# A change to a kernel

A Trainium2 kernel in Tile. Each change is traced through the code before it is run; then its result is given, and at the end why.

## The inputs

From the reference program:

~~~python
D_MODEL = 2048
BATCH = 1
SEQ = 256
DEPTH = 1
N_MEM = 256
RET_HEADS = 8
RET_QK_DIM = 128
RET_V_DIM = 256
D_RET_QK = RET_HEADS * RET_QK_DIM
D_RET_V = RET_HEADS * RET_V_DIM
RET_CHUNK = 128
RNN_WIDTH = D_MODEL
RNN_BLOCKS = 16
RNN_BLOCK = RNN_WIDTH // RNN_BLOCKS
RNN_CONV = 4
RG_C = 8.0
XA_HEADS = 4
XA_HEAD_DIM = D_MODEL // XA_HEADS
D_FF = 5632
FFN_CONV = 3
ROPE_BASE = 10000.0
NORM_EPS = 1e-6
GN_EPS = 1e-5
MAX_POS_OFFSET = 1024
kernel_name = "hybrid_retention_rglru_gated_merge"
~~~

The reference program's inputs, by name, type and shape:

~~~text
x: float32 [1, 256, 2048]
mem: float32 [1, 256, 2048]
positions: int32 [1, 256]
norm_mix_w: float32 [1, 2048]
w_in: float32 [1, 2048, 14336]
ret_gn_w: float32 [1, 2048]
rnn_conv_w: float32 [1, 4, 2048]
rnn_conv_b: float32 [1, 2048]
rg_w_a: float32 [1, 16, 128, 128]
rg_b_a: float32 [1, 2048]
rg_w_x: float32 [1, 16, 128, 128]
rg_b_x: float32 [1, 2048]
rg_lambda: float32 [1, 2048]
w_proj_ret: float32 [1, 2048, 2048]
w_proj_rnn: float32 [1, 2048, 2048]
w_mix_out: float32 [1, 2048, 2048]
norm_xa_w: float32 [1, 2048]
norm_mem_w: float32 [1, 2048]
xa_w_q: float32 [1, 2048, 2048]
xa_w_k: float32 [1, 2048, 2048]
xa_w_v: float32 [1, 2048, 2048]
xa_w_o: float32 [1, 2048, 2048]
norm_ffn_w: float32 [1, 2048]
ffn_w_up: float32 [1, 2048, 11264]
ffn_conv_w: float32 [1, 3, 11264]
ffn_conv_b: float32 [1, 11264]
ffn_w_down: float32 [1, 5632, 2048]
final_norm_w: float32 [2048]
~~~

## The kernel

This version passes the check below. Parts that the changes do not touch are left out, as marked.

~~~python
from contextlib import ExitStack, nullcontext
import numpy as np
import concourse.bass as bass
import concourse.tile as tile
from concourse import mybir
from concourse._compat import with_exitstack
F32 = mybir.dt.float32
F32R = mybir.dt.float32r
I32 = mybir.dt.int32
U16 = mybir.dt.uint16
AF = mybir.ActivationFunctionType
ALU = mybir.AluOpType
AX = mybir.AxisListType
P = 128
D = 2048
S = 256
NT = D // P
HEADS = 8
DK = 128
DV = 256
XH = 4
XD = D // XH
FF = 5632
NF = FF // P
BW = 512
KC = 4
KH = 2
RAW_BUFS = 3
PART_BUFS = 6
AHEAD = 2
WARM = 7
FREE = 300
RG_WAIT = 3
EPS = 1e-6
GN_EPS = 1e-5
FF_PARTS = [4, 4, 3]
EARLY = [2, 2, 4, 4, 4]
SEVEN = (2, 5)
SEVEN_O = (3, 5)
SEVEN_U = (4,)
SEVEN_V = (5,)
O_Q, O_K, O_V, O_G = 0, 1024, 2048, 4096
O_XR, O_YR, O_GA, O_GB = 6144, 8192, 10240, 12288
C_INVF, C_SIGN, C_DEC = 0, 1, 2
C_WIDTH = C_DEC + HEADS * S
def constants():
# ... lines 47 to 52 left out
    c[:, C_SIGN] = np.where(np.arange(P) < half, 1.0, -1.0)
    rel = np.arange(S, dtype=np.float64)[None, :] - np.arange(P, dtype=np.float64)[:, None]
    for h in range(HEADS):
        lg = np.log1p(-(2.0 ** (-5.0 - h)))
        dec = np.where(rel >= 0, np.exp(lg * np.maximum(rel, 0.0)), 0.0) * DK**-0.5
        c[:, C_DEC + h * S : C_DEC + (h + 1) * S] = dec
    return c
def both(w, c, seven=SEVEN, row=0, nk=NT, apart=BW):
    return w, row, nk, (c, c + apart, seven)
def weight_plan():
    plan = []
    for g in range(2):
        keys = [("w_in", 0, NT, c + g * BW) for c in (O_Q, O_K)]
        values = [("w_in", 0, NT, O_V + b * BW) for b in range(2)]
        plan += keys + [both("w_in", O_V + 1024, SEVEN_V)] if g else [keys[0], values[0], keys[1], values[1]]
        plan.append(both("w_in", O_G + g * 1024))
    for b in range(4):
        plan += [("w_in", 0, NT, c + b * BW) for c in (O_XR, O_YR)]
    plan += [("w_in", 0, NT, O_GB + b * BW) for b in range(2)] + [both("w_proj_rnn", 0)]
    plan += [both("w_in", O_GB + 1024), both("w_proj_rnn", 1024)]
    plan += [both(w, c + b * BW) for w, c in (("w_in", O_GA), ("w_proj_ret", 0)) for b in (0, 2)]
    plan += [("w_mix_out", 0, NT, b * BW) for b in range(4)]
    plan += [(w, 0, NT, b * BW) for b in range(4) for w in ("xa_w_k", "xa_w_q")]
    plan += [("xa_w_v", 0, NT, b * BW) for b in range(4)]
    plan += [both("xa_w_o", 0, SEVEN_O)] + [("xa_w_o", 0, NT, b * BW) for b in (2, 3)]
    for kind, *a in ff_plan():
        if kind == "down" and sum(a) < NF // 4:
            plan += [both("ffn_w_down", b * BW, SEVEN, a[0] * BW, 4 * a[1]) for b in (0, 2)]
        elif kind == "down":
            plan += [("ffn_w_down", a[0] * BW, 4 * a[1], b * BW) for b in range(4)]
        else:
            plan.append(both("ffn_w_up", a[0] * BW, SEVEN_U, apart=FF))
    return plan
def gate_up_at():
    return [w for w, *_ in weight_plan()].index("ffn_w_up")
def ff_plan():
    out, b0 = [], 0
    for nb_ in FF_PARTS:
        ups = [("up", b) for b in range(b0, b0 + nb_)]
        if b0:
            ups[1:1] = [("down",) + before]
        out += ups
        before = (b0, nb_)
        b0 += nb_
    return out + [("down",) + before]
def pieces(i, nk, c):
    sizes = EARLY if i < 2 else [KH] * (nk // KH) if isinstance(c, tuple) else [KC] * (nk // KC)
    return [(sum(sizes[:j]), n) for j, n in enumerate(sizes)]
def in_turn(products):
    return [c for o in products for c in o[:-1]] + [o[-1] for o in products]
def by_halves(products):
    return [c for part in (slice(0, 2), slice(2, 4)) for o in products for c in o[part]]
def weight_stream():
    out = [
        [(w, row + k * P, n, (*c[:2], k // KH in c[2]) if isinstance(c, tuple) else c) for k, n in pieces(i, nk, c)]
        for i, (w, row, nk, c) in enumerate(weight_plan())
    ]
    out[:2] = [[one for pair in zip(*out[:2]) for one in pair]]
    out[-4:-1] = [in_turn(out[-4:-1])]
    i = [c[0][0] for c in out].index("w_mix_out")
    out[i : i + 3] = [by_halves(out[i : i + 3])]
    return [one for chunks in out for one in chunks]
def chunk(inputs, name, row, n, c):
    if isinstance(c, tuple):
        a, b = (chunk(inputs, name, row, n, one) for one in c[:2])
        order = (b[:, 0], a[:, 0], b[:, 1], a[:, 1]) if c[2] else (a[:, 0], a[:, 1], b[:, 0], b[:, 1])
        return np.stack(order, axis=1)
    w = np.asarray(inputs[name])[0][row : row + n * P, c : c + BW].reshape(n, P, BW)
    return w.transpose(1, 0, 2)
def weights_in_order(inputs):
    out = [chunk(inputs, *one).reshape(-1) for one in weight_stream()[1:]]
    return np.concatenate(out)
@with_exitstack
def hybrid_layer(
    ctx: ExitStack,
    tc: tile.TileContext,
    x: bass.AP,
    mem: bass.AP,
    positions: bass.AP,
    rg_w_a: bass.AP,
    rg_w_x: bass.AP,
    final_norm_w: bass.AP,
    wall: bass.AP,
    consts: bass.AP,
    head: bass.AP,
    x_t: bass.AP,
    mem_t: bass.AP,
    by_feature: bass.AP,
    out: bass.AP,
):
    nc = tc.nc
    act, dve, pe, pool, sp = nc.scalar, nc.vector, nc.tensor, nc.gpsimd, nc.sync
    cp = ctx.enter_context(tc.tile_pool(name="cp", bufs=1))
    wp = ctx.enter_context(tc.tile_pool(name="wp", bufs=2))
    bp = ctx.enter_context(tc.tile_pool(name="bp", bufs=29))
    tp = ctx.enter_context(tc.tile_pool(name="tp", bufs=10))
    sp_ = ctx.enter_context(tc.tile_pool(name="sp", bufs=2))
    pm = ctx.enter_context(tc.tile_pool(name="pm", bufs=3, space=bass.MemoryType.PSUM))
    px = ctx.enter_context(tc.tile_pool(name="px", bufs=2, space=bass.MemoryType.PSUM))
    count = [0]
    def nm(s):
        count[0] += 1
        return f"{s}_{count[0]}"
    def big(shape, dt=F32, s="b"):
        return bp.tile(shape, dt, tag="big", name=nm(s))
    def tmp(s="t"):
        return tp.tile([P, 2, S], F32, tag="tmp", name=nm(s))
    def acc():
        return pm.tile([P, 2, BW], F32, tag="acc", name=nm("acc"))
    def small(shape=(P, 2, S)):
        return px.tile(list(shape), F32, tag="sm", name=nm("sm"))
    def load_rows(src, c, cs=slice(0, BW), t=None):
        if t is None:
            t = big([P, 2, BW], s="nat")
        rows = src[0].rearrange("(t p) d -> p t d", p=P)
        sp.dma_start(out=t[:, :, cs], in_=rows[:, :, c * BW + cs.start : c * BW + cs.stop])
        return t
    def load(out, in_, pin):
        i = sp.dma_start(out=out, in_=in_)
        if pin:
            tc.keep_in_program_order(i)
    def load_half(src, i):
        t = big([P, 2 * BW], s="nat")
        load(t, src[0, i // 2 * P : (i // 2 + 1) * P, i % 2 * 2 * BW : (i % 2 + 1) * 2 * BW], src is x)
        return t
    NF2 = 2 * NF
    pa = cp.tile([P, P], F32, name="pa")
    pb = cp.tile([P, 80], F32, name="pb")
    pf = cp.tile([P, 4, NF2], F32, name="pf")
    cid = cp.tile([P, C_DEC], F32, name="cid")
    invf = cid[:, C_INVF : C_INVF + 1]
    sign = cid[:, C_SIGN : C_SIGN + 1]
    ones = cp.tile([P, P], F32, name="ones")
    dve.memset(ones, 1.0)
    mhalf = cp.tile([P, 8], F32, name="mhalf")
    dve.memset(mhalf, -0.5)
    early = sp_.tile([P, 1], F32, tag="pt3", bufs=2, name="early")
    act.activation(early, ones[:, 0:1], AF.Identity, scale=ones[:, 1:2])
    warm = px.tile([P, 2, S], F32, tag="sm", name="warm")
    for _ in range(WARM):
        pe.matmul(warm[:, 0, 0:P], ones, ones, start=True, stop=True)
    def mm(*a, **k):
        tc.keep_in_program_order(pe.matmul(*a, **k))
    plan = weight_plan()
    stream = weight_stream()
    ahead, taken, gemms = [], [0], [0]
    xin = []
    def load_x(n):
        while len(xin) < n:
            xin.append(load_half(x, len(xin)))
    at, scale0, split = [0], [], []
    landed = []
    def behind_of(t, by):
        tc.keep_in_program_order(pool.tensor_copy(t[:, 0, 0:1], by))
    behind = []
    in_order = {sum(len(pieces(i, a[2], a[3])) for i, a in enumerate(plan[: gate_up_at()])) + 5}
    def prefetch(n):
        while len(ahead) < n and taken[0] < len(stream):
            i = taken[0]
            name, row, nk, c = stream[i]
            taken[0] += 1
            if i == 0:
                both = wp.tile([P, KC, BW], F32, tag="raw", bufs=RAW_BUFS, name=nm("raw"))
                flat = both.rearrange("p k n -> p (k n)")[:, 0 : NT + KH * (S + BW)]
                cut = NT + S + BW
                for cs in (slice(0, cut), slice(cut, NT + KH * (S + BW))):
                    load(flat[:, cs], head[:, cs], True)
                both = flat[:, NT:].rearrange("p (k n) -> p k n", k=KH)
                scale0.append(flat[:, 0:NT])
                landed.append(flat[:, 0:1])
                raw = both[:, :, S:]
                xs.raw.append(both[:, :, 0:S])
            else:
                if isinstance(c, tuple):
                    nk *= 2
                size = nk * P * BW
                src = wall[at[0] : at[0] + size].rearrange("(p k n) -> p k n", p=P, k=nk)
                at[0] += size
            if i == 0:
                pass
            elif i < 4:
                raw = big([P, KH, BW], s="raw")
                if i == 1:
                    landed.append(raw[:, 0, 0:1])
# ... lines 237 to 239 left out
            else:
                raw = wp.tile([P, KC, BW], F32, tag="raw", bufs=RAW_BUFS, name=nm("raw"))
            k2 = row // (KH * P)
            early = i < 2 * len(EARLY)
            own = early and i % 2 == 0
            cuts = () if i == 0 else range(0, nk + 1, KH) if i < 6 else (0, nk)
            if own:
                xs.load(k2 + 1)
# ... lines 248 to 278 left out
    def weight_parts(src, pieces_=None):
        n = src.shape[1]
        hi, lo = (wp.tile([P, KH, BW], F32R, tag=a, bufs=PART_BUFS, name=nm(a)) for a in ("hi", "lo"))
        for cs in pieces_ or (slice(0, n),):
            act.copy(hi[:, cs], src[:, cs])
            dve.tensor_tensor(out=lo[:, cs], in0=src[:, cs], in1=hi[:, cs].bitcast(F32), op=ALU.subtract)
        return [(hi[:, i, :], lo[:, i, :]) for i in range(n)]
    def split_first(src):
        hi, lo = (wp.tile([P, KH, BW], F32R, tag=a, bufs=PART_BUFS, name=nm(a)) for a in ("hi", "lo"))
        for i, copy in enumerate((dve.tensor_copy, act.copy)):
            copy(hi[:, i : i + 1], src[:, i : i + 1])
            with tc.issue_after(split[i]):
                dve.tensor_tensor(
                    out=lo[:, i : i + 1], in0=src[:, i : i + 1], in1=hi[:, i : i + 1].bitcast(F32), op=ALU.subtract
                )
        return [(hi[:, i, :], lo[:, i, :]) for i in range(KH)]
    def seven_parts(raw):
        b12, b11, b22, b21 = (raw[:, i, :] for i in range(4))
        p1, p3 = weight_parts(raw[:, 1:3])
        (p2,) = weight_parts(raw[:, 3:4])
        for o, a, b in ((b11, b12, b11), (b12, b12, b22), (b22, b11, b22), (b21, b22, b21)):
            dve.tensor_tensor(out=o, in0=a, in1=b, op=ALU.add)
        q3, q1 = weight_parts(raw[:, 0:2])
        q2, q4 = weight_parts(raw[:, 2:4])
        return [p1, p3, p2, q1, q3, q2, q4]
    pending, step = [], [0]
    def later(n, fn):
        pending.append((step[0] + n + 1, fn))
    def chunks(nk, w, row, c):
        i = gemms[0]
        assert plan[i] == (w, row, nk, c), (i, w, row, nk, c)
        gemms[0] += 1
        for k, n in pieces(i, nk, c):
            prefetch(1)
            (r_, c_), parts = ahead.pop(0)
            assert (r_, c_) == (row + k * P, (*c[:2], k // KH in c[2]) if isinstance(c, tuple) else c)
            prefetch(AHEAD)
            yield k, n, parts
# ... lines 317 to 321 left out
    def ended(steps):
        for a in steps:
            pass
        return a
    def products_n(o, sx, hi, lo, tt, start, stop):
        h = sx[:, tt * P : (tt + 1) * P]
        l = sx[:, S + tt * P : S + (tt + 1) * P]
        mm(o, h, hi, start=start, stop=False)
        mm(o, l, hi, start=False, stop=False)
        yield
        mm(o, h, lo, start=False, stop=stop)
        yield
    def steps_n(w, row, st, nk, col):
        a = acc()
        first = gemms[0] == 0
        for k0, n, parts in chunks(nk, w, row, col):
            def tile_(tt, kk):
                k = k0 + kk
                hi, lo = parts[kk]
                return products_n(a[:, tt, :], st[k // 2][:, k % 2, :], hi, lo, tt, k == 0, k == nk - 1)
            if first and k0 == 0:
                for kk in range(n):
                    for _ in zip(*(tile_(tt, kk) for tt in range(2))):
                        pass
            else:
                for tt in range(2):
                    for kk in range(n):
                        for _ in tile_(tt, kk):
                            pass
                    if tt == 0 and isinstance(st, Pairs):
                        st[min(NT, k0 + 3 * n) // 2 - 1]
            yield a
    def gemm_n(*args):
        return ended(steps_n(*args))
    token_sums = {}
    def sums_of(t, src=None, scale=None):
        if id(t) in token_sums:
            return token_sums[id(t)][1]
        if src is None:
            src = big([P, 2, S], s="g")
            dve.tensor_tensor(
                out=src, in0=t[:, :, 0:S].bitcast(F32), in1=t[:, :, S:BW].bitcast(F32), op=ALU.add
            )
        o = big([P, 2, 4, P], F32R, s="ts")
        s = tmp("tq").rearrange("p a (b n) -> p (a b) n", b=2)
        a = src.rearrange("p j (i n) -> p (j i) n", i=2)
        dve.tensor_tensor(out=s[:, 0:2], in0=a[:, 0:2], in1=a[:, 1::2], op=ALU.subtract)
        dve.tensor_tensor(out=s[:, 2], in0=s[:, 1], in1=a[:, 0], op=ALU.subtract)
        dve.tensor_tensor(out=s[:, 3], in0=a[:, 2], in1=s[:, 2], op=ALU.add)
        if scale is None:
            act.copy(o[:, 0], s)
            dve.tensor_tensor(out=o[:, 1], in0=s, in1=o[:, 0].bitcast(F32), op=ALU.subtract)
        else:
            act.mul(o[:, 0], s, scale)
            dve.scalar_tensor_tensor(
                out=o[:, 1], in0=s, scalar=scale, in1=o[:, 0].bitcast(F32), op0=ALU.mult, op1=ALU.subtract
            )
        token_sums[id(t)] = (t, o)
        return o
    def with_sums(out, seven, src, scale=None):
        t = split_pair(src, scale)
        if len(out) in seven:
            sums_of(t, src, scale)
        out.append(t)
    def steps_pair(w, row, st, nk, c1, c2, seven=SEVEN):
        last = max(seven)
        banks, begun = {}, set()
        banks["p2"], banks["p4"] = (lambda a: (a[:, 0, :], a[:, 1, :]))(acc())
        banks["x3"], banks["n"] = (small((P, BW)) for _ in range(2))
        def rows_of(name, left, right, end):
            o = banks[name]
            for i, (a, b) in enumerate(((0, 0), (1, 0), (0, 1))):
                mm(o, left[a], right[b], start=name not in begun, stop=end and i == 2, skip_group_check=True)
                begun.add(name)
        o1 = o2 = None
        for k0, n, parts in chunks(nk, w, row, (c1, c2, seven)):
            k2 = k0 // KH
            for i in seven:
                if k2 < i <= k2 + 3 and (not isinstance(st, list) or i < len(st)):
                    sums_of(st[i])
            t = st[k2]
            own = [
                [(t[:, j, i * P : (i + 1) * P], t[:, j, S + i * P : S + (i + 1) * P]) for j in range(2)]
                for i in range(2)
            ]
            if k2 in seven:
                if "p1" not in banks:
                    for a, b in (("p1", "p6"), ("p7", "x5")):
                        two = acc()
                        banks[a], banks[b] = two[:, 0, :], two[:, 1, :]
                ts = sums_of(t)
                s3, s1, s2, s4 = ((ts[:, 0, i, :], ts[:, 1, i, :]) for i in range(4))
                lefts = (own[0][0], s4, own[0][1], s1, s3, s2, own[1][1])
                for name, l, r in zip(("p1", "x3", "p2", "x5", "p7", "p6", "p4"), lefts, parts):
                    rows_of(name, l, r, k2 == last and name in ("p1", "x5", "p7", "p6"))
                if k2 == last:
                    o1, o2 = (big([P, 2, BW], s="o") for _ in range(2))
                    with tc.high_priority(FREE):
                        act.copy(o1[:, 0, :], banks["p1"])
                        for o, a, b, op in (
                            (o2[:, 0, :], o1[:, 0, :], banks["p6"], ALU.add),
                            (o1[:, 1, :], o2[:, 0, :], banks["p7"], ALU.add),
                            (o2[:, 1, :], banks["x5"], o1[:, 1, :], ALU.subtract),
                            (o2[:, 0, :], banks["x5"], o2[:, 0, :], ALU.subtract),
                        ):
                            dve.tensor_tensor(out=o, in0=a, in1=b, op=op)
            else:
                end = k0 + n == nk
                for b, names in enumerate((("p2", "p4"), ("x3", "n"))):
                    for tt, name in enumerate(names):
                        for j in range(KH):
                            rows_of(name, own[tt][j], parts[b * KH + j], end and j == KH - 1)
            yield o1, o2
        with tc.high_priority(FREE):
            for o, a in ((o1[:, 0, :], "p2"), (o1[:, 1, :], "p4"), (o2[:, 0, :], "x3"), (o2[:, 1, :], "n")):
                dve.tensor_tensor(out=o, in0=o, in1=banks[a], op=ALU.add)
    def pair(*args):
        return ended(steps_pair(*args))
    def product(o, l, r, start, stop):
        for i, (a, b) in enumerate(((l[0], r[0]), (l[0], r[1]), (l[1], r[0]))):
            mm(o, a, b, start=start and i == 0, stop=stop and i == 2, skip_group_check=True)
    def halves(t, j, cs=slice(0, S)):
        return t[:, j, cs], t[:, j, S + cs.start : S + cs.stop]
    def by_dma(rows, then, wait=1, pin=False):
        planes = big([P, 2, 2, BW], U16, s="pl")
        turned_ = big([P, 2, 4, S], U16, s="pt")
        words = rows.bitcast(U16).rearrange("p t (n h) -> p t h n", h=2)
        for tt in range(2):
            with tc.high_priority(FREE):
                act.copy(planes[:, tt], words[:, tt])
            turning = sp.dma_start_transpose(
                out=turned_.rearrange("p h f s -> p (h f) s")[:, :, tt * P : (tt + 1) * P],
                in_=planes[:, tt].rearrange("p h n -> p (h n)"),
            )
            if pin:
                behind.append(turning.ins)
        def join():
            f = big([P, 4, S], s="f")
            halves_ = f.bitcast(U16).rearrange("p f (s h) -> p h f s", h=2)
            for tt in range(2):
                cs = slice(tt * P, (tt + 1) * P)
                act.copy(halves_[:, :, :, cs], turned_[:, :, :, cs])
            then(f)
        later(wait, join)
    def turned_rows(a, r, then, wait=1, urgent=True):
        rows = big([P, 2, BW], s="rows")
        with tc.high_priority(FREE) if urgent else nullcontext():
            for tt in range(2):
                if r is None:
                    dve.tensor_copy(rows[:, tt, :], a[:, tt, :])
                else:
                    dve.tensor_scalar_mul(rows[:, tt, :], a[:, tt, :], r[:, tt : tt + 1])
        by_dma(rows, then, wait)
    def split_pair(src, scale=None):
        t = big([P, 2, BW], F32R, s="s")
        if scale is None:
            act.copy(t[:, :, 0:S], src)
            dve.tensor_tensor(out=t[:, :, S:BW], in0=src, in1=t[:, :, 0:S].bitcast(F32), op=ALU.subtract)
        else:
            act.mul(t[:, :, 0:S], src, scale)
            dve.scalar_tensor_tensor(
                out=t[:, :, S:BW], in0=src, scalar=scale, in1=t[:, :, 0:S].bitcast(F32),
                op0=ALU.mult, op1=ALU.subtract,
            )
        return t
    def split_rows(a, r):
        hi, lo = (big([P, 2, BW], F32R, s="v") for _ in range(2))
        for tt in range(2):
            c = r[:, tt : tt + 1]
            act.mul(hi[:, tt, :], a[:, tt, :], c)
            dve.scalar_tensor_tensor(
                out=lo[:, tt, :], in0=a[:, tt, :], scalar=c, in1=hi[:, tt, :].bitcast(F32),
                op0=ALU.mult, op1=ALU.subtract,
            )
        return hi, lo
    def split_cols(src, wcol):
        t = big([P, 2, BW], F32R, s="s")
        for j in range(2):
            act.activation(t[:, j, 0:S], src[:, j, :], AF.Identity, scale=wcol(j))
            low = dve.scalar_tensor_tensor(
                out=t[:, j, S:BW], in0=src[:, j, :], scalar=wcol(j), in1=t[:, j, 0:S].bitcast(F32),
                op0=ALU.mult, op1=ALU.subtract,
            )
            if len(split) < KH:
                split.append(low.ins)
        return t
    half_rs0 = cp.tile([P, 2], F32, name="half_rs0")
    def col(t, base):
        return lambda i: t[:, base + i : base + i + 1]
    p_cb = col(pa, 80)
    def p_mix(i):
        return (scale0[0] if i < KH else pa)[:, i : i + 1]
    def p_cw(i, t):
        return pa[:, 16 + i * 16 + t : 17 + i * 16 + t]
    p_xa, p_mem, p_ffn = (col(pb, b) for b in (32, 48, 64))
    def sum_squares(rows, ss, i):
        tc.keep_in_program_order(act.activation(rows, rows, AF.Square, accum_out=ss[:, i // 2, i % 2 : i % 2 + 1]))
    def sums():
        return sp_.tile([P, 2, 4], F32, tag="ss0", name=nm("ss"))
    def rstd_rows(ss):
        var = sp_.tile([P, 2], F32, tag="var", name=nm("var"))
        dve.tensor_reduce(out=var, in_=ss, axis=AX.X, op=ALU.add)
        return rsqrt_small(var, 2, 1.0 / D, EPS)
    ss0 = sums()[:, :, 0:2]
    def rsqrt_small(ap, n, scale, eps):
        v = sp_.tile([P, n], F32, tag="rv", bufs=4, name=nm("rv"))
        dve.tensor_scalar(out=v, in0=ap, scalar1=scale, scalar2=eps, op0=ALU.mult, op1=ALU.add)
        o = sp_.tile([P, n], F32, tag="ro", bufs=5, name=nm("ro"))
        pool.tensor_tensor(out=o, in0=v, in1=mhalf[:, 0:n], op=ALU.pow)
        return o
    class Pairs(list):
        def __init__(self, src, wcol, more):
            self.src, self.wcol, self.more, self.raw = src, wcol, more, []
        def load(self, n):
            while len(self.raw) < n:
                k2 = len(self.raw)
                many = 1 if k2 < 2 else 2
                t = big([P, 2 * many, S], s="xt")
                src = self.src[:, 2 * k2 : 2 * (k2 + many), :]
                if self is xs and k2 == 2:
                    behind_of(t, landed[1])
                load(t, src, self is xs)
                self.raw += [t[:, 2 * i : 2 * i + 2, :] for i in range(many)]
        def __getitem__(self, i):
            while len(self) <= i:
                k2 = len(self)
                self.load(min(NT // 2, k2 + self.more))
                self.append(split_cols(self.raw[k2], lambda j: self.wcol(2 * k2 + j)))
            return list.__getitem__(self, i)
    xs = Pairs(x_t, p_mix, 1)
# ... lines 552 to 558 left out
    rs0 = rstd_rows(ss0)
# ... lines 560 to 562 left out
    cos = cp.tile([P, S], F32, name="cos")
    sin = cp.tile([P, S], F32, name="sin")
    TWO_PI = 2.0 * np.pi
# ... lines 566 to 568 left out
    MAGIC = 12582912.0
# ... lines 570 to 583 left out
    q0 = ended(q_steps)
    later(0, tables)
    def rotated(q):
        cb = cos[:, None, :].to_broadcast([P, 2, S])
        ta, tb = tmp("ta"), tmp("tb")
        dve.tensor_tensor(out=ta, in0=q, in1=cb, op=ALU.mult)
        for lo_, hi_ in ((0, 64), (64, 128)):
            dve.tensor_tensor(
                out=tb[lo_:hi_], in0=q[64 - lo_ : 128 - lo_],
                in1=sin[64 - lo_ : 128 - lo_, None, :].to_broadcast([64, 2, S]), op=ALU.mult,
            )
        dve.tensor_add(ta, ta, tb)
        return split_pair(ta)
    ret, words = [], []
    def split_head(h):
        f = words[h // 2][:, 2 * (h % 2) : 2 * (h % 2) + 2, :]
        ret.append(split_cols(f, lambda j: half_gn[:, 2 * h + j : 2 * h + j + 1]))
        if h in SEVEN:
            sums_of(ret[h])
    def retain(g, qr, kr, vs, dec, gates):
        stats = sp_.tile([P, 8, 2], F32, tag="mv", name=nm("mv"))
        raws = []
        def scores(hh):
# ... lines 607 to 611 left out
            pr_ = tp.tile([P, 384], F32, tag="pret", bufs=2, name=nm("pret"))
            dve.tensor_tensor(out=pr_[:, 0:S], in0=sc[:, 0:S], in1=dec[:, hh, :], op=ALU.mult)
            dve.tensor_tensor(out=pr_[:, S:384], in0=sc[:, S:384], in1=dec[:, hh, 0:P], op=ALU.mult)
            phi, plo = (tp.tile([P, 384], F32R, tag="tmp", name=nm("ps")) for _ in range(2))
            act.copy(phi, pr_)
            dve.tensor_tensor(out=plo, in0=pr_, in1=phi.bitcast(F32), op=ALU.subtract)
            later(0, lambda: values(hh, phi, plo))
        def values(hh, phi, plo):
            vc = slice((hh % 2) * DV, (hh % 2 + 1) * DV)
            v0, v1 = ([t[:, tt, vc] for t in vs[hh // 2]] for tt in range(2))
            p0, p1, p2 = ([t[:, c * P : (c + 1) * P] for t in (phi, plo)] for c in range(3))
            ro = small()
# ... lines 624 to 626 left out
            bn = sp_.tile([P, 2, 6], F32, tag="bn", name=nm("bn"))
# ... lines 628 to 635 left out
        def normalise():
            rstd = rsqrt_small(stats[:, :, 1], 8, 1.0, GN_EPS).rearrange("p (h t) -> p h t", t=2)
            for tt in range(2):
                dve.tensor_scalar_mul(rstd[:, :, tt], rstd[:, :, tt], rs0[:, tt : tt + 1])
            for hh in range(4):
                for tt in range(2):
# ... lines 642 to 647 left out
            def two_heads(i):
                rows = big([P, 2, BW], s="rows")
                for hh in (2 * i, 2 * i + 1):
                    for tt in range(2):
                        c = (hh % 2) * DV
                        act.mul(rows[:, tt, c : c + DV], raws[hh][:, tt, :], rstd[:, hh, tt : tt + 1])
                by_dma(rows, words.append, 4)
            for i in range(2):
                later(i, lambda i=i: two_heads(i))
        for hh in range(4):
            later(hh, lambda hh=hh: scores(hh))
    for g in range(2):
        dec = big([P, 4, S], s="dec")
        vs, turned = [], ([], [])
        for b, o in enumerate((O_Q, O_K)):
            def rotate_both(f, o=turned[b]):
                o.append(rotated(f[:, 0:2, :]))
                later(0, lambda: o.append(rotated(f[:, 2:4, :])))
            a = gemm_n("w_in", 0, xs, NT, o + g * BW) if g + b else q0
            turned_rows(a, rs0, rotate_both, 2 - b if g + b else 3, g + b > 0)
            if b == 1:
                sp.dma_start(
                    out=dec,
                    in_=consts[:, C_DEC + g * 4 * S : C_DEC + (g + 1) * 4 * S].rearrange("p (h s) -> p h s", s=S),
                )
            if g == 0:
                v = gemm_n("w_in", 0, xs, NT, O_V + b * BW) if b else ended(v_steps)
                vs.append(split_rows(v, rs0))
        if g == 1:
            vs += [split_rows(v, rs0) for v in pair("w_in", 0, xs, NT, O_V + 1024, O_V + 1024 + BW, SEVEN_V)]
        qr, kr = turned
        gates = []
        c = O_G + g * 1024
        for a in pair("w_in", 0, xs, NT, c, c + BW):
            t = big([P, 2, BW], s="gate")
            for tt in range(2):
                act.activation(t[:, tt, :], a[:, tt, :], AF.Tanh, scale=half_rs0[:, tt : tt + 1])
            dve.scalar_tensor_tensor(out=a, in0=t, scalar=1.0, in1=a, op0=ALU.add, op1=ALU.mult)
            gates.append(a)
        retain(g, qr, kr, vs, dec, gates)
    token_sums.clear()
    lam = pb[:, 0:16]
    def sm16(s):
        return cp.tile([P, 16], F32, name=s)
    lt = tmp("lt")
    l_abs, l_z, l_s, l_s2, l_p = (lt[:, 0, 16 * i : 16 * i + 16] for i in range(5))
    dve.scalar_tensor_tensor(out=l_abs, in0=lam, scalar=-1.0, in1=lam, op0=ALU.mult, op1=ALU.max)
    act.activation(l_z, l_abs, AF.Exp, scale=-1.0)
    dve.tensor_scalar_add(l_s, l_z, 2.0)
    dve.reciprocal(l_s, l_s)
    dve.tensor_mul(l_s, l_s, l_z)
# ... lines 699 to 713 left out
    def parts_of(src, copy, minus):
        hi, lo = (big(list(src.shape), F32R, s="rp") for _ in range(2))
        copy(hi, src)
        minus.tensor_tensor(out=lo, in0=src, in1=hi.bitcast(F32), op=ALU.subtract)
        return hi, lo
    def recur(b, wparts, xparts, xr, pr, aa, tt_, ti):
        for j in (2 * pr, 2 * pr + 1):
            t = 4 * b + j
            c1 = slice(t, t + 1)
            gp = small()
            for i in range(2):
# ... lines 725 to 727 left out
            tr = tp.tile([P, S], F32, tag="tr", bufs=2, name=nm("tr"))
            with tc.high_priority(FREE):
                act.activation(tr, gp[:, 0, :], AF.Tanh, scale=0.5, bias=half_ba[:, c1])
                act.activation(ti[:, j, :], gp[:, 1, :], AF.Tanh, scale=0.5, bias=half_bx[:, c1])
            act.activation(aa[:, j, :], tr, AF.Exp, scale=neg_half_c[:, c1], bias=neg_half_c[:, c1])
            act.activation(tt_[:, j, :], tr, AF.Tanh, scale=half_c[:, c1], bias=half_c[:, c1])
        cs = slice(2 * pr, 2 * pr + 2)
        a2 = tmp("a2")
# ... lines 736 to 750 left out
    for b in range(4):
        rgw = big([P, 2, 4, P], s="rgw")
        for i, src in enumerate((rg_w_a, rg_w_x)):
            sp.dma_start(out=rgw[:, i], in_=src[0, 4 * b : 4 * b + 4].rearrange("g i j -> i g j"))
        xr, wparts = {}, []
        later(2, lambda wparts=wparts, rgw=rgw: wparts.extend(parts_of(rgw, pool.tensor_copy, pool)))
        def conv_x(f, b=b, xr=xr, wparts=wparts):
            xr[0] = big([P, 4, S], s="xr")
            for j in range(4):
                t = 4 * b + j
# ... lines 761 to 767 left out
            three, xparts = [], parts_of(xr[0], act.copy, dve)
            def both(pr):
                if pr == 0:
                    three.extend(big([P, 4, S], s=n) for n in ("aa", "tt", "ti"))
                recur(b, wparts, xparts, xr[0], pr, *three)
            for pr in range(2):
                later(RG_WAIT + pr, lambda pr=pr: both(pr))
        def gelu_y(f, xr=xr):
            for pr in range(2):
# ... lines 777 to 783 left out
            for pr in range(2):
# ... lines 785 to 787 left out
                rnn.append(split_pair(o, 0.5))
        turned_rows(gemm_n("w_in", 0, xs, NT, O_XR + b * BW), rs0, conv_x)
        turned_rows(gemm_n("w_in", 0, xs, NT, O_YR + b * BW), rs0, gelu_y, 6)
    def tanh_rows(t, a):
        for tt in range(2):
            act.activation(t[:, tt, :], a[:, tt, :], AF.Tanh, scale=half_rs0[:, tt : tt + 1])
        return t
    def gated(t, z):
        dve.scalar_tensor_tensor(out=z, in0=t, scalar=1.0, in1=z, op0=ALU.add, op1=ALU.mult)
    merged = []
    def turn_merged(f):
        for pr in range(2):
            merged.append(split_pair(f[:, 2 * pr : 2 * pr + 2, :], 0.5))
    ts, mb = [], []
    for b in range(2):
        ts.append(tanh_rows(big([P, 2, BW], s="sig"), gemm_n("w_in", 0, xs, NT, O_GB + b * BW)))
        if b == 0:
            for i, k2 in enumerate(SEVEN):
                later(1 + 2 * i, lambda k2=k2: sums_of(rnn[k2]))
    for b in (0, 2):
        if b:
            ts = [tanh_rows(a, a) for a in pair("w_in", 0, xs, NT, O_GB + b * BW, O_GB + (b + 1) * BW)]
        for t, z in zip(ts, pair("w_proj_rnn", 0, rnn, NT, b * BW, (b + 1) * BW)):
            gated(t, z)
            mb.append(z)
    for h in range(HEADS):
        later(4 + h, lambda h=h: split_head(h))
    ts = []
    for b in (0, 2):
        ts += [tanh_rows(a, a) for a in pair("w_in", 0, xs, NT, O_GA + b * BW, O_GA + (b + 1) * BW)]
    for b in (0, 2):
        for i, m in enumerate(pair("w_proj_ret", 0, ret, NT, b * BW, (b + 1) * BW)):
            gated(ts[b + i], m)
            dve.tensor_add(m, m, mb[b + i])
            by_dma(m, turn_merged, 1 + (b + i == 3))
    hrow = [load_rows(x, c) for c in range(4)]
    mnat = [load_half(mem, i) for i in range(4)]
    ms = Pairs(mem_t, p_mem, 3)
    def residual(w, st, out, wcol, steps=None):
        ss = sums()
        products = [steps_n(w, 0, st, NT, b * BW) for b in range(4)]
        sources = []
        for b in range(4):
            if steps:
                steps(b)
                if b == 0:
                    for one in products[:3]:
                        for _ in range(2):
                            next(one)
            elif b == 0:
                sources += pair(w, 0, st, NT, 0, BW, SEVEN_O)
            h = hrow[b]
            dve.tensor_add(h, h, sources.pop(0) if sources else ended(products[b]))
            by_dma(h, lambda f, b=b: turn(f, b, out, wcol), 1 + (b == 1), b == 3 and steps is None)
            if b < 2:
                later(2 + b, lambda h=h, b=b: squares(h, ss, b))
            else:
                squares(h, ss, b)
        return ss
    def turn(f, b, out, wcol):
        for pr in range(2):
            out.append(split_cols(f[:, 2 * pr : 2 * pr + 2, :], lambda j: wcol(4 * b + 2 * pr + j)))
    def squares(y, ss, i):
        for tt in range(2):
            square(y[:, tt, :], ss[:, tt, i : i + 1])
    def square(y, o):
        junk = tp.tile([P, BW], F32, tag="tmp", name=nm("junk"))
        act.activation(junk[:, 0 : y.shape[1]], y, AF.Square, accum_out=o)
    rsms = []
    def memory_steps(b):
        if b == 0:
            ss = sums()[:, :, 0:2]
            for c in range(4):
                later(5 + c, lambda c=c: sum_squares(mnat[c], ss, c))
            later(9, lambda: rsms.append(rstd_rows(ss)))
        if b == 2:
            ms.load(2)
            for k2 in range(4):
                later(2 + k2, lambda k2=k2: ms[k2])
    h1s = []
    ss1 = residual("w_mix_out", merged, h1s, p_xa, memory_steps)
    lscale = sp_.tile([P, 2], F32, tag="ls", name="lscale")
    dve.tensor_scalar_mul(lscale, rstd_rows(ss1), float(XD**-0.5))
    pTs, probs = [], []
    def softmax(b, q, k):
        lg = small()
        for tt in range(2):
            for i in range(4):
                product(
                    lg[:, tt, :], halves(q[i // 2], i % 2, slice(tt * P, (tt + 1) * P)),
                    halves(k[i // 2], i % 2), i == 0, i == 3,
                )
        mx, nb, sm, rsm = (sp_.tile([P, 2], F32, tag=f"sx{i}", name=nm("sx")) for i in range(4))
        dve.tensor_reduce(out=mx, in_=lg, axis=AX.X, op=ALU.max)
        dve.scalar_tensor_tensor(out=nb, in0=mx, scalar=-1.0, in1=lscale, op0=ALU.mult, op1=ALU.mult)
        if b % 2 == 0:
            probs.append(big([P, 2, BW], s="prob"))
        pr_ = probs[-1][:, :, (b % 2) * S : (b % 2 + 1) * S]
        for tt in range(2):
            c1 = slice(tt, tt + 1)
            act.activation(
                pr_[:, tt, :], lg[:, tt, :], AF.Exp, scale=lscale[:, c1], bias=nb[:, c1], accum_out=sm[:, c1]
            )
        dve.reciprocal(rsm, sm)
        for tt in range(2):
            dve.tensor_scalar_mul(pr_[:, tt, :], pr_[:, tt, :], rsm[:, tt : tt + 1])
        if b % 2 == 1:
            by_dma(probs[-1], lambda f: pTs.extend(f[:, 2 * i : 2 * i + 2, :] for i in range(2)))
    def split_block(f, out, seven=()):
        for pr in range(2):
            with_sums(out, seven, f[:, 2 * pr : 2 * pr + 2, :])
        return out
    def key_query(b):
        ks = []
        turned_rows(gemm_n("xa_w_k", 0, ms, NT, b * BW), rsms[0], lambda f: split_block(f, ks))
        def query(f):
            qs = split_block(f, [])
            later(1, lambda: softmax(b, qs, ks))
        turned_rows(gemm_n("xa_w_q", 0, h1s, NT, b * BW), None, query)
    for b in range(XH):
        key_query(b)
    osp = []
    def attend(b, v):
        phi, plo = (tp.tile([P, 2, S], F32R, tag="tmp", name=nm("ps")) for _ in range(2))
        act.copy(phi, pTs[b])
        dve.tensor_tensor(out=plo, in0=pTs[b], in1=phi.bitcast(F32), op=ALU.subtract)
        a = acc()
        for tt in range(2):
            cs = slice(tt * P, (tt + 1) * P)
            for kt in range(2):
                product(
                    a[:, tt, :], (phi[:, kt, cs], plo[:, kt, cs]), [t[:, kt, :] for t in v], kt == 0, kt == 1
                )
        turned_rows(a, None, lambda f: split_block(f, osp, SEVEN_O))
    for b in range(XH):
        v = split_rows(gemm_n("xa_w_v", 0, ms, NT, b * BW), rsms[0])
        later(1, lambda b=b, v=v: attend(b, v))
    h2s = []
    ss2 = residual("xa_w_o", osp, h2s, p_ffn)
    rs2 = rstd_rows(ss2)
    def conv(z, t0, dst):
        for j in range(z.shape[1]):
            t = t0 + j
            y = dst[:, j, :]
            act.activation(y, z[:, j, :], AF.Identity, scale=pf[:, 2, t : t + 1], bias=pf[:, 3, t : t + 1])
            for s in range(1, 3):
                dve.scalar_tensor_tensor(
                    out=y[:, s:S], in0=z[:, j, 0 : S - s], scalar=pf[:, 2 - s, t : t + 1], in1=y[:, s:S],
                    op0=ALU.mult, op1=ALU.add,
                )
    def gate_up(gt, vl, hid, seven):
        for pr in range(2):
            cs = slice(2 * pr, 2 * pr + 2)
            th, o = tmp("ft"), tmp("fo")
            act.activation(th, gt[:, cs, :], AF.Tanh, scale=0.5)
            dve.scalar_tensor_tensor(out=o, in0=th, scalar=1.0, in1=gt[:, cs, :], op0=ALU.add, op1=ALU.mult)
            dve.tensor_tensor(out=o, in0=o, in1=vl[:, cs, :], op=ALU.mult)
            with_sums(hid, seven, o, 0.5)
    class Hidden:
        def __init__(self, hid, b0):
            self.hid, self.b0 = hid, b0
        def __getitem__(self, i):
            return self.hid[self.b0 + i // 2][i % 2]
    def down(b0, hid, n):
        for b in (0, 2):
            for i, z in enumerate(pair("ffn_w_down", b0 * BW, hid, n, b * BW, (b + 1) * BW)):
                dve.tensor_add(hrow[b + i], hrow[b + i], z)
    def down_final(b0, hid, n):
        steps = [steps_n("ffn_w_down", b0 * BW, hid, n, b * BW) for b in range(3)]
        for st in steps:
            for _ in range(n // KC - 1):
                next(st)
        for b, st in enumerate(steps):
            h = hrow[b]
            dve.tensor_add(h, h, ended(st))
            finish(b)
        last_down(b0, hid, n, 3)
    def last_down(b0, hid, n, b):
        h = hrow[b]
        half = sp_.tile([P, 1], F32, tag="half", bufs=1, name="half")
        dve.memset(half, 0.5)
        accs = [acc() for _ in range(3)]
        parts = [p for _, _, ps in chunks(n, "ffn_w_down", b0 * BW, b * BW) for p in ps]
        def total(o, tt, cs):
            for k in range(n):
                hi, lo = (t[:, cs] for t in parts[k])
                for _ in products_n(o, hid[k // 2][:, k % 2, :], hi, lo, tt, k == 0, k == n - 1):
                    pass
        for tt in range(2):
            last = big([P, BW + 1], s="last")
            before = sp_.tile([P, 1], F32, tag="pt3", bufs=2, name=nm("pt3"))
            if tt == 0:
                total(accs[0][:, 0, :], tt, slice(0, BW))
            for c in range(2):
# ... lines 982 to 987 left out
                junk = tp.tile([P, S + 1], F32, tag="tr", bufs=2, name=nm("junk"))
# ... lines 989 to 997 left out
            r = sp_.tile([P, 1], F32, tag="ro", bufs=5, name=nm("ro"))
            pool.tensor_tensor(out=r, in0=ss3[:, tt, 4:5], in1=mhalf[:, 0:1], op=ALU.pow)
            scaled = wp.tile([P, 4, BW], F32, tag="raw", bufs=RAW_BUFS, name=nm("out"))
            whole = scaled.rearrange("p c n -> p (c n)")
            for a in (0, S):
                dve.tensor_scalar_mul(scaled[:, 0, a : a + S], hrow[0][:, tt, a : a + S], r)
            act.mul(scaled[:, 1, :], hrow[1][:, tt, :], r)
            dve.tensor_scalar_mul(scaled[:, 2, :], hrow[2][:, tt, :], r)
            act.mul(scaled[:, 3, 0:S], last[:, 0:S], r)
            dve.scalar_tensor_tensor(
                out=scaled[:, 3, S:BW], in0=last[:, S:BW], scalar=r, in1=wfin[1][:, 1, S:BW],
                op0=ALU.mult, op1=ALU.mult,
            )
            for cs in (slice(0, S), slice(S, 2 * BW), slice(2 * BW, D)):
                sp.dma_start(out=out[0, tt * P : (tt + 1) * P, cs], in_=whole[:, cs])
    ss3 = sp_.tile([P, 2, 5], F32, tag="ss3", bufs=1, name="ss3")
    def finish(b):
        for tt in range(2):
            y = hrow[b][:, tt, :]
            square(y, ss3[:, tt, b : b + 1])
            dve.tensor_tensor(out=y, in0=y, in1=wfin[b // 2][:, b % 2, :], op=ALU.mult)
    def up(b, hid, seven):
        gt, vl = (big([P, 4, S], s=a) for a in ("fg", "fv"))
        def value(f):
            conv(f, NF + 4 * b, vl)
            gate_up(gt, vl, hid, seven)
        two = pair("ffn_w_up", 0, h2s, NT, b * BW, FF + b * BW, SEVEN_U)
        for a, then, wait in zip(two, (lambda f: conv(f, 4 * b, gt), value), (1, 3)):
            with tc.high_priority(FREE):
                for tt in range(2):
                    act.mul(a[:, tt, :], a[:, tt, :], rs2[:, tt : tt + 1])
            by_dma(a, then, wait)
    hid = {}
    for kind, b, *n in ff_plan():
        if kind == "up":
            b0 = max(one[1] for one in ff_plan() if one[0] == "down" and one[1] <= b)
            seven = tuple(i - 2 * (b - b0) for i in SEVEN) if b0 < sum(FF_PARTS[:2]) else ()
            up(b, hid.setdefault(b, []), seven)
        else:
            final = b + n[0] == NF // 4
            if final:
                wfin = []
                for i in range(2):
                    t = big([P, 2, BW], s="wf")
                    sp.dma_start(
                        out=t.rearrange("p a n -> p (a n)"),
                        in_=final_norm_w[i * 1024 : (i + 1) * 1024].partition_broadcast(P),
                    )
                    wfin.append(t)
            (down_final if final else down)(b, Hidden(hid, b), 4 * n[0])
_INS = ["x", "mem", "positions", "rg_w_a", "rg_w_x", "final_norm_w"]
_BY_FEATURE = [
# ... lines 1050 to 1052 left out
def kernel(**inputs):
# ... lines 1054 to 1059 left out
    given["consts"] = constants()
    given["head"] = None
    for name in ("x", "mem"):
        by_feature = given[name][0].T.reshape(NT, P, S)
# ... lines 1064 to 1070 left out
    for name, a in given.items():
        arrays[f"in_{name}"] = a
        args.append(
            nc.dram_tensor(f"in_{name}", a.shape, mybir.dt.from_np(a.dtype), kind="ExternalInput").ap()
        )
    args.append(nc.dram_tensor("out_0", (1, S, D), F32, kind="ExternalOutput").ap())
    with tile.TileContext(nc) as tc:
        hybrid_layer(tc, *args)
    res = run_bass_kernel_spmd(nc, [arrays], core_ids=[0])
    return res.results[0]["out_0"]
~~~

## The check

Each version is built for the chip and then run in the instruction-level simulator with its race detector on. The run must end, and the outputs must be finite and agree with the reference within bounds. A version can fail by a data race, a semaphore race, a deadlock, NaN or inf, wrong values, a read of memory that it has not written, or a refusal by the build. The simulator fills memory that was never written with NaN and refuses most reads of bytes that still belong to an earlier tile. Tile gives a tile its slot at its first write; tiles of one tag take their slots in the order in which the code first writes them, while other ready work may be reordered; a deadlock over slots is found when the kernel is built. The race detector takes semaphore waits and drains, with what follows from them, as order. Queue order serves between TensorE's matmuls and transposes, except in the row-tile case below; on another engine it does not order a compute instruction's write after an earlier compute instruction's read, whatever the distance. It also counts as data races, when nothing orders them, two engines on one PSUM bank and 32-partition quadrant, reads included; two matmuls from different row tiles of one tiling mode into one bank and quadrant; and two Pool instructions in which different Q7 cores both read or both write the same 16 partitions, the cores being counted from each operand's start partition. A wait on an engine's compute instruction covers its earlier compute instructions. Most reads of SBUF or PSUM bytes last written under another tensor's name are refused, padding included.

## Change 1, to the kernel above

~~~diff
--- before.py
+++ after.py
@@ -72,8 +72,8 @@
     plan += [both("w_in", O_GB + 1024), both("w_proj_rnn", 1024)]
     plan += [both(w, c + b * BW) for w, c in (("w_in", O_GA), ("w_proj_ret", 0)) for b in (0, 2)]
     plan += [("w_mix_out", 0, NT, b * BW) for b in range(4)]
-    plan += [(w, 0, NT, b * BW) for b in range(4) for w in ("xa_w_k", "xa_w_q")]
-    plan += [("xa_w_v", 0, NT, b * BW) for b in range(4)]
+    plan += [both(w, b * BW) for b in (0, 2) for w in ("xa_w_k", "xa_w_q")]
+    plan += [both("xa_w_v", 0)] + [("xa_w_v", 0, NT, b * BW) for b in (2, 3)]
     plan += [both("xa_w_o", 0, SEVEN_O)] + [("xa_w_o", 0, NT, b * BW) for b in (2, 3)]
     for kind, *a in ff_plan():
         if kind == "down" and sum(a) < NF // 4:
@@ -148,6 +148,7 @@
     tp = ctx.enter_context(tc.tile_pool(name="tp", bufs=10))
     sp_ = ctx.enter_context(tc.tile_pool(name="sp", bufs=2))
     pm = ctx.enter_context(tc.tile_pool(name="pm", bufs=3, space=bass.MemoryType.PSUM))
+    home = ctx.enter_context(tc.tile_pool(name="home", bufs=4, space=bass.MemoryType.DRAM))
     px = ctx.enter_context(tc.tile_pool(name="px", bufs=2, space=bass.MemoryType.PSUM))
     count = [0]
     def nm(s):
@@ -383,7 +384,8 @@
         if len(out) in seven:
             sums_of(t, src, scale)
         out.append(t)
-    def steps_pair(w, row, st, nk, c1, c2, seven=SEVEN):
+    def steps_pair(w, row, st, nk, c1, c2):
+        seven = plan[gemms[0]][3][2]
         last = max(seven)
         banks, begun = {}, set()
         banks["p2"], banks["p4"] = (lambda a: (a[:, 0, :], a[:, 1, :]))(acc())
@@ -674,7 +676,7 @@
                 v = gemm_n("w_in", 0, xs, NT, O_V + b * BW) if b else ended(v_steps)
                 vs.append(split_rows(v, rs0))
         if g == 1:
-            vs += [split_rows(v, rs0) for v in pair("w_in", 0, xs, NT, O_V + 1024, O_V + 1024 + BW, SEVEN_V)]
+            vs += [split_rows(v, rs0) for v in pair("w_in", 0, xs, NT, O_V + 1024, O_V + 1024 + BW)]
         qr, kr = turned
         gates = []
         c = O_G + g * 1024
@@ -835,7 +837,7 @@
                         for _ in range(2):
                             next(one)
             elif b == 0:
-                sources += pair(w, 0, st, NT, 0, BW, SEVEN_O)
+                sources += pair(w, 0, st, NT, 0, BW)
             h = hrow[b]
             dve.tensor_add(h, h, sources.pop(0) if sources else ended(products[b]))
             by_dma(h, lambda f, b=b: turn(f, b, out, wcol), 1 + (b == 1), b == 3 and steps is None)
@@ -864,8 +866,14 @@
             ms.load(2)
             for k2 in range(4):
                 later(2 + k2, lambda k2=k2: ms[k2])
-    h1s = []
+    h1s, parked = [], []
+    def park(h):
+        t = home.tile([P, 2, BW], F32, tag="home", name=nm("home"))
+        sp.dma_start(out=t, in_=h)
+        parked.append(t)
     ss1 = residual("w_mix_out", merged, h1s, p_xa, memory_steps)
+    for h in hrow:
+        park(h)
     lscale = sp_.tile([P, 2], F32, tag="ls", name="lscale")
     dve.tensor_scalar_mul(lscale, rstd_rows(ss1), float(XD**-0.5))
     pTs, probs = [], []
@@ -897,15 +905,18 @@
         for pr in range(2):
             with_sums(out, seven, f[:, 2 * pr : 2 * pr + 2, :])
         return out
-    def key_query(b):
-        ks = []
-        turned_rows(gemm_n("xa_w_k", 0, ms, NT, b * BW), rsms[0], lambda f: split_block(f, ks))
-        def query(f):
-            qs = split_block(f, [])
-            later(1, lambda: softmax(b, qs, ks))
-        turned_rows(gemm_n("xa_w_q", 0, h1s, NT, b * BW), None, query)
-    for b in range(XH):
-        key_query(b)
+    keys, queries = {}, {}
+    def turned_pair(w, st, b, r, out):
+        for i, a in enumerate(pair(w, 0, st, NT, b * BW, (b + 1) * BW)):
+            if r is not None:
+                with tc.high_priority(FREE):
+                    for tt in range(2):
+                        act.mul(a[:, tt, :], a[:, tt, :], r[:, tt : tt + 1])
+            o = out[b + i] = []
+            by_dma(a, lambda f, o=o: split_block(f, o), 1 + i)
+    def attention(b):
+        for i in (b, b + 1):
+            softmax(i, queries[i], keys[i])
     osp = []
     def attend(b, v):
         phi, plo = (tp.tile([P, 2, S], F32R, tag="tmp", name=nm("ps")) for _ in range(2))
@@ -919,9 +930,22 @@
                     a[:, tt, :], (phi[:, kt, cs], plo[:, kt, cs]), [t[:, kt, :] for t in v], kt == 0, kt == 1
                 )
         turned_rows(a, None, lambda f: split_block(f, osp, SEVEN_O))
-    for b in range(XH):
+    for b in (0, 2):
+        turned_pair("xa_w_k", ms, b, rsms[0], keys)
+        if b:
+            attention(0)
+        turned_pair("xa_w_q", h1s, b, None, queries)
+    for b, a in enumerate(pair("xa_w_v", 0, ms, NT, 0, BW)):
+        v = split_rows(a, rsms[0])
+        later(b, lambda b=b, v=v: attend(b, v))
+    attention(2)
+    for b in (2, 3):
         v = split_rows(gemm_n("xa_w_v", 0, ms, NT, b * BW), rsms[0])
         later(1, lambda b=b, v=v: attend(b, v))
+    for b in range(4):
+        t = big([P, 2, BW], s="nat")
+        sp.dma_start(out=t, in_=parked[b])
+        hrow[b] = t
     h2s = []
     ss2 = residual("xa_w_o", osp, h2s, p_ffn)
     rs2 = rstd_rows(ss2)
@@ -1021,7 +1045,7 @@
         def value(f):
             conv(f, NF + 4 * b, vl)
             gate_up(gt, vl, hid, seven)
-        two = pair("ffn_w_up", 0, h2s, NT, b * BW, FF + b * BW, SEVEN_U)
+        two = pair("ffn_w_up", 0, h2s, NT, b * BW, FF + b * BW)
         for a, then, wait in zip(two, (lambda f: conv(f, 4 * b, gt), value), (1, 3)):
             with tc.high_priority(FREE):
                 for tt in range(2):
~~~

### Trace

1. The diff, hunk by hunk.
 - `weight_plan`: `xa_w_k` and `xa_w_q` become four `both` entries, b = 0 and 2, with the default `SEVEN = (2, 5)`. `xa_w_v` becomes one `both` entry and two single entries.
 - New DRAM pool `home`, bufs=4, tag "home".
 - `steps_pair` loses its argument `seven` and reads `plan[gemms[0]][3][2]`; three callers drop the argument.
 - `park` writes each `hrow` tile to DRAM after the first residual.
 - `key_query` goes; `turned_pair` and `attention` come. They touch tag "big" (29 slots) and tag "sm" (2 PSUM slots).
 - The k, q and v loops are reordered; `hrow` is reloaded into new "big" tiles before `xa_w_o`.

2. Does the plan agree with the calls? New plan order: k pair 0, q pair 0, k pair 2, q pair 2, v pair 0, v 2, v 3. The code runs `turned_pair("xa_w_k", ms, 0)`, `turned_pair("xa_w_q", h1s, 0)`, the same for 2, then `pair("xa_w_v", ...)`, then two `gemm_n`. These match. Host packing uses the same `weight_stream`, so `wall` follows.

3. Is `plan[gemms[0]]` the right entry? `steps_pair` is a generator, and `pair` exhausts it at once. Its first line runs before `chunks` does `gemms[0] += 1`, so the index is that of the entry about to be consumed. For `ffn_w_up` it yields `SEVEN_U`, for `O_V + 1024` `SEVEN_V`, for `xa_w_o` `SEVEN_O`, for a non-final down `SEVEN`. The assertion in `chunks` then compares `(c1, c2, seven)` with the same tuple. Closed.

4. Parking. `sp.dma_start(out=t, in_=h)` writes a `home` tile [P, 2, 512] from `hrow[b]`, four tiles in all. The reload `sp.dma_start(out=t, in_=parked[b])` reads the same tile name in full. The writes come after the `tensor_add` into h, and Tile tracks the accesses on both sides. `squares` only reads h. After the park the four `hrow` slots can be released, since the next use of `hrow` is the new tile. This closes with the DMA write covering every byte.

5. Are the operands of `softmax` present in Python? After q pair 0, `by_dma(a, ..., 1 + i)` leaves joins at steps s+2 and s+3. K pair 2 has 16/2 = 8 chunks, so both joins run inside it, and `queries[0]`, `queries[1]` hold two tiles each before `attention(0)`. `queries[2]`, `queries[3]` fill during the v pair, before `attention(2)`. `pTs[0]` and `pTs[1]` fill during q pair 2, before `attend(0)` runs in v 2. The lines of `chunks` that advance the steps are partly left out, but the joins must run there for the passing code to work too. No empty list is indexed.

6. Engine legality of the new operands. `act.mul(a[:, tt, :], a[:, tt, :], r[...])` is an SBUF tile in place with a [P, 1] scale. `by_dma` reads `a` as U16 from SBUF, as it does for `m` in the merge. `split_rows(a, rsms[0])` accepts an SBUF source. Nothing here touches PSUM from a forbidden engine.

7. Slots of tag "big": how many are held while k pair 2 runs? Every tile here takes 4 KiB, one slot each.
 - `ms`: 8 tiles from `split_cols`, still read by v pair 0, v 2 and v 3.
 - Sums of `ms[2]` and `ms[5]`: `big([P, 2, 4, P])`, 2 tiles. `token_sums` returns the same tiles for k pair 2 and for the v pair, so they stay.
 - `h1s`: 8 tiles, read again by q pair 2.
 - Sums of `h1s[2]` and `h1s[5]`: 2 tiles, read again by q pair 2.
 - `keys[0]`, `keys[1]`: `split_block` makes 2 tiles each, 4 in all, read first by `attention(0)`.
 - `queries[0]`, `queries[1]`: 4 tiles, also read first by `attention(0)`.
 The total is 8 + 2 + 8 + 2 + 4 + 4 = 28 of 29. Parking took `hrow` out of this count already.

8. Do the transients of the q turn fit? Before the queries exist, 24 are held. `o1`, `o2` bring 26, planes 27, turned 28; `o1` is released after its planes copies, planes after its transposes. Each release there depends only on earlier work. Then f, two s tiles, next f, two s tiles pass in turn, leaving 28. No stop yet.

9. What does k pair 2 need next? At `k2 == last`, which is 5, it runs
 `o1, o2 = (big([P, 2, BW], s="o") for _ in range(2))`.
 First writes: `act.copy(o1[:, 0, :], banks["p1"])`, then `dve.tensor_tensor` into `o2[:, 0, :]`. By chunk k2 = 5 the joins of step 5 (steps s+2, s+3) have come earlier in the code, so the queries have taken their slots first. `o1` takes slot 29. `o2` is the thirtieth.

10. Can one of the 28 be released before `o2` is written? `ms`, `h1s` and both sets of sums have readers in later pairs, which cannot finish before this pair: `mm` uses `tc.keep_in_program_order`. `keys[0..1]` and `queries[0..1]` are released only after the matmuls of `attention(0)`, which the code writes after `turned_pair("xa_w_k", ms, 2, ...)`. `o1` itself is read by the writes into `o2` and by the turn afterwards.

11. Might the softmax matmuls run ahead while `o2` waits? Those of chunks k2 = 6 and 7 write only `p2`, `p4`, `x3`, `n` and need no `o2`, so TensorE can reach the softmax. But `lg = small()` needs a slot of tag "sm", which has `bufs=2`. `banks["x3"], banks["n"]` hold both, and they are released only by the closing loop `dve.tensor_tensor(out=o, in0=o, in1=banks[a], op=ALU.add)`, whose outputs for `x3` and `n` are `o2[:, 0, :]` and `o2[:, 1, :]`. So `lg` waits for `o2`, and `o2` waits for the readers of `lg`'s operands. The ring is closed.

12. Is the count robust? One slot over is a narrow margin, so each member is checked. `split_pair` makes `big([P, 2, BW], F32R)`, and `split_block` calls it for pr 0 and 1, hence 2 per head. `SEVEN` is the default in `both(w, b * BW)`, so both sources have two sums. Old code held keys and queries for about one head at a time and no sums of `ms` or `h1s`, with 4 `hrow` tiles; the new code gives up those 4, adds 4 sums and holds 8 parts. No printed line shares or frees a tile among the 28. Unseen persistent "big" tiles could only raise the total.

13. The remaining places. Q pair 2 and the v part come later, after keys and queries 0 and 1 would go. Reloading `hrow` takes four slots when `h1s` is finished. No earlier race shows: Tile orders the DRAM accesses, and the PSUM tiles keep their tags.

14. Weighing: the shortage in steps 7 to 11 depends on tile lifetimes and first-write order, not on timing, so it holds on every schedule. The forecast is a deadlock over slots, found when the kernel is built, at `o2` of the second `xa_w_k` pair.

Verdict before the run: it deadlocks (chance of passing: 10 in 100).

### Result

The version deadlocked.

~~~text
DeadlockException: Deadlock detected!
Tile o_1577_8447 (needed by I-8449, InstTensorTensor from kernel.py::429) is waiting for a slot of tag 'big' of pool 'bp' (bufs=29); all of that tag's slots are held by o_1576_8446, s_1307_7109, s_1308_7114, s_1334_7246, s_1335_7251, s_1337_7258, s_1350_7313, s_1357_7354, s_1359_7362, s_1360_7367, s_1366_7406, s_1404_7567, s_1405_7572, s_1428_7668, s_1434_7707, s_1445_7759, s_1451_7798, s_1477_7942, s_1478_7945, s_1490_7993, s_1491_7996, s_1545_8287, s_1546_8290, s_1555_8329, s_1556_8332, ts_1396_7499, ts_1436_7714, ts_1469_7874, ts_1485_7960.
Tile raw_1636_8757 (needed by I-8758, InstDMACopy from kernel.py::172) is waiting for a slot of tag 'raw' of pool 'wp' (bufs=3); all of that tag's slots are held by raw_1608_8623, raw_1617_8669, raw_1626_8715.
Tile sm_1592_8541 (needed by I-8542, InstMatmult from kernel.py::196) is waiting for a slot of tag 'sm' of pool 'px' (bufs=2); all of that tag's slots are held by sm_1528_8202, sm_1529_8203.
Tile hi_1613_8637 (needed by I-8639, InstTensorCopy from kernel.py::284) is waiting for a slot of tag 'hi' of pool 'wp' (bufs=6); all of that tag's slots are held by hi_1579_8455, hi_1581_8459, hi_1584_8489, hi_1586_8493, hi_1609_8625, hi_1611_8629.
If the tiles on a line above must be live at the same time, raise bufs= for their tag or give some of them another tag.
  line 1101, in kernel: with tile.TileContext(nc) as tc:
~~~

## Trying a fix

Steps 7 to 11 found it: o_1577_8447, needed by I-8449, is the `o2` of step 9. Its line lists o_1576_8446, 24 `s` and four `ts` tiles, which is step 7's 28 plus `o1`. sm_1592_8541 is step 11's `lg`.

~~~diff
--- before.py
+++ after.py
@@ -914,8 +914,8 @@
                         act.mul(a[:, tt, :], a[:, tt, :], r[:, tt : tt + 1])
             o = out[b + i] = []
-            by_dma(a, lambda f, o=o: split_block(f, o), 1 + i)
+            by_dma(a, o.append, 1 + i)
     def attention(b):
         for i in (b, b + 1):
-            softmax(i, queries[i], keys[i])
+            softmax(i, *(split_block(t[i][0], []) for t in (queries, keys)))
     osp = []
     def attend(b, v):
~~~

Each waiting head of keys or queries now holds one `f` instead of two `s` tiles, so the second key pair holds 24, or 26 with `o1` and `o2`. The tightest place is `attention(0)`: 24, two turned key blocks and the four `s` tiles of head 0, less the query `f` already split, reach 29, an exact fit. Those tiles leave through earlier work. The first deadlock may still hide a later one, or a value fault in the new pairs or the parking. Chance of passing: 77 in 100.

The patched version passed the check.

The run confirms that every tile finds a slot, and that the key and query pairs and the parking keep the outputs within bounds; the patched version was not run on a chip. The forecast's exact fit of 29 is a count that the pass does not measure. The patch cures the shortage by keeping one turned block, in place of two split tiles, for each head of keys or queries that waits. The splits now come in `attention`, not at the joins.

## Why change 1 failed

The rule is Tile's slot rule: a tile takes its slot at its first write, first writes within a tag follow the code, and the slot stays taken until the tile's last use is done. A wait for a slot that only later code frees, where that code waits on the same tile, cannot end.

Before the change `key_query(b)` took one head at a time, with its softmax due soon after the join, and neither `ms` nor `h1s` had cached sums.

On a chip. The build stops while the instructions are being ordered, so no program exists and nothing reaches a chip.

The trace in hindsight. Steps 7 to 11 decided it, and they hold.

Step 5 leaned on left-out lines with "the joins must run there". The result settles that doubt for the first query pair, since all eight key and query parts were in slots when `o2` asked. It also settles step 12's doubt about unseen persistent tiles: none is on the list. Step 4's release of the `hrow` slots is confirmed, as no `nat` tile is among the holders. The failing version never got as far as the reload and the value pair. The patched version did, and passed with both as the change wrote them.

To carry over. When products are paired or reordered so that operands and cached sums live across several of them, count the tiles still to be read at each new output's first write, and check whether the code that would free one waits, directly or through another tile's slot, on that same output.
